# A change to a kernel

A Trainium2 kernel in raw Bass. Each change is traced through the code before it is run; then its result is given, and at the end why.

## The inputs

From the reference program:

~~~python
D_MODEL = 1024
BATCH = 1
SEQ = 256
DEPTH = 2
N_Q_HEADS = 8
N_KV_HEADS = 2
HEAD_DIM = 64
Q_GROUP = N_Q_HEADS // N_KV_HEADS
WINDOW = 128
BLOCK = 128
ROPE_THETA = 500000.0
ROT_DIM = HEAD_DIM // 4
ATTN_WIDTH = N_Q_HEADS * HEAD_DIM
KV_WIDTH = N_KV_HEADS * HEAD_DIM
NEG_INF = -1e30
CONV_WIDTH = D_MODEL // 2
CONV_K = 3
SSM_WIDTH = D_MODEL // 2
SSM_GROUP = 16
SSM_GROUPS = SSM_WIDTH // SSM_GROUP
SSM_STATE = 64
DT_MIN = 1e-3
DT_MAX = 1e-1
N_BRANCH = 3
GATE_WIDTH = N_BRANCH * D_MODEL
FFN_HIDDEN = -(-8 * D_MODEL // (3 * 256)) * 256
NORM_EPS = 1e-6
IN_SIZES = (ATTN_WIDTH, KV_WIDTH, KV_WIDTH, CONV_WIDTH, CONV_WIDTH, CONV_WIDTH, SSM_WIDTH, GATE_WIDTH)
IN_COLS = sum(IN_SIZES)
IN_SPLITS = tuple(int(v) for v in np.cumsum(IN_SIZES)[:-1])
EPS = 1e-6
CHUNK = 128
RET_HEADS = 4
RET_DK = 256
RET_DV = 512
RET_QK = RET_HEADS * RET_DK
RET_V = RET_HEADS * RET_DV
ROPE_BASE = 10000.0
SSD_INNER = 2 * D_MODEL
SSD_HEADDIM = 64
SSD_GROUPS = 4
SSD_STATE = 128
def setup_inputs(seed=0):
    out = dict(first_inputs(seed))
    for name, value in second_inputs(seed + 1).items():
        if name != "x":
            out[name + "_2"] = value
    return out
def setup_inputs(seed=0):
    import zlib
    import numpy as np
    out = dict(_drawn_inputs(seed))
    spreads = {}
    factors = {'b_gate': 5.222,
     'attn_sinks': 2.931,
     'ssm_a_re': 8.0,
     'ssm_b_re': 3.067,
     'ssm_b_im': 3.123,
     'ssm_c_re': 3.103,
     'ssm_c_im': 3.126,
     'conv_b_2': 2.879,
     'd_skip_2': 5.741,
     'ssd_norm_w_2': 3.835,
     'norm_ffn_w_2': 2.796,
     'final_norm_w_2': 2.89}
    for name, (base, spread) in spreads.items():
        noise = np.random.default_rng([zlib.crc32(name.encode()), seed]).standard_normal(out[name].shape)
        drawn = base * np.exp(spread * noise) if base else spread * noise
        out[name] = __import__('jax').numpy.asarray(drawn.astype(out[name].dtype))
    for name, factor in factors.items():
        out[name] = (out[name] * factor).astype(out[name].dtype)
    return out
~~~

## The kernel

This version passes the check below. Parts that the changes do not touch are left out, as marked.

~~~python
from contextlib import ExitStack
import concourse.bass as bass
from concourse import mybir
ALU = mybir.AluOpType
ACT = mybir.ActivationFunctionType
AX_X = mybir.AxisListType.X
F32 = mybir.dt.float32
F32R = mybir.dt.float32r
BF16 = mybir.dt.bfloat16
P = 128
T = 256
D = 1024
KD = D // P
DEPTH = 2
# ... lines 15 to 24 left out
SCORE_BANKS = 0, 1, 2
ROPE_BANKS = 2, 3, 0
N1 = 512 // P
STEP = 4
CH = T // STEP
PAIRS = 16
PC = 32
# ... lines 32 to 42 left out
SH, SP_, SG = 32, 64, 4
# ... lines 44 to 46 left out
P1 = {}
# ... lines 48 to 51 left out
    P1[_name] = (_at, _at + _n)
# ... lines 53 to 64 left out
for _name, _n in (("ones_d", P), ("ones_i", P), ("ident", P), ("g_mid", KD), ("g_final", KD),
                  ("rope_c", T), ("rope_s", T), ("rope_r", P), ("mask", TRI)):
# ... lines 67 to 83 left out
def raw_end(n):
    return V0 if n == 0 else U0
ORDER1 = (
    {
# ... lines 88 to 90 left out
        7: (("prep_d",), ("rope", 2)),
        9: (("scaled",),),
        10: (("rope_mul", 0),),
        12: (("out_table",),),
# ... lines 95 to 112 stand in the diff
        33: (("scores", 1), ("scores", 2)),
        34: (("mask", 1),),
        35: (("mask", 2), ("scores", 3), ("mask", 3), ("scores", 4)),
# ... lines 116 to 132 stand in the diff
        3: (("scaled",), ("h", 0), ("h", 1), ("h", 2), ("h", 3), ("lows",)),
# ... lines 134 to 149 stand in the diff
        25: (("rot", 3), ("scan",)),
        27: (("scores", 0), ("scores", 1)),
# ... lines 152 to 160 stand in the diff
        44: (("pv_lo", 0), ("pt", 1)),
        45: (("gelu_lo",), ("pt_copy", 1)),
        46: (("pv", 0), ("pv", 1), ("pv_copy", 0), ("pv_lo", 1)),
        47: (("pt", 2), ("pt", 3), ("pt_copy", 2), ("pt_copy", 3)),
        48: (("pv", 2), ("pv", 3), ("pv_copy", 1), ("pt", 4), ("pt", 5), ("pt_copy", 4), ("pt_copy", 5)),
        49: (("pv", 4), ("pv", 5), ("pt", 6), ("pt_copy", 6), ("pt", 7), ("pt_copy", 7), ("pv_lo", 2),
            ("pv_copy", 2)),
        50: (("pv_lo", 3), ("pv", 6), ("pv", 7), ("pv_copy", 3)),
# ... lines 169 to 220 left out
    after = {0: ("mean",), 1: ("roots",), 2: ("tok",), 3: ("h", 0), 4: ("h", 1), 5: ("h", 2), 6: ("h", 3), 7: ("lows",),
             8: ("plain",), 9: ("moved",), 10: ("dt",), 11: ("dt_copy",), 12: ("dt_rows",), 13: ("softplus",)}
# ... lines 223 to 260 left out
P_N = max(P1_N, P2_N)
C1_FIRST = C1["rope_c"][0]
def hybrid_kernel(nc, weights, x_t, p_d, c1_d, c2_d, decay_d, out_t):
    with ExitStack() as ctx:
        top = [16512]
        def place(name, shape, dtype=F32, at=None, lead=0):
            n = 4
            for v in shape[1:]:
                n *= v
            n += 4 * lead
            if at is None:
                at = top[0]
                top[0] += -(-n // 32) * 32
            assert at + n <= nc.sbuf_usable_end, (name, at + n)
            if lead:
                flat = nc.alloc_sbuf_tensor_at(name, [shape[0], n // 4], dtype, offset=at)
                return flat[:, lead:].rearrange("p (a b) -> p a b", a=shape[1])
            return nc.alloc_sbuf_tensor_at(name, shape, dtype, offset=at)
# ... lines 279 to 300 left out
        p_at = top[0]
        p1 = place("p1", [P, P_N])
        fac = place("fac", [P, 2 * STEP, PAIRS])
        arena = top[0]
        def in_arena(name, at, shape, dtype=F32, lead=0):
            return place(name, shape, dtype, arena + at, lead)
# ... lines 307 to 315 left out
        u = in_arena("u", 24576, [P, N1, STEP, CH])
# ... lines 317 to 320 left out
        tm = in_arena("tm", 55296, [P, 2, PAIRS * CH])
        xst = in_arena("xst", 63488, [P, 2, PAIRS, CH])
        cab = in_arena("cab", 71680, [P, 2, PAIRS, PC])
        turn = in_arena("turn", 75776, [P, 2, PAIRS, CH])
        decay = in_arena("decay", 83968, [P, PAIRS, CH])
        probt = in_arena("probt", 88064, [P, 2, TRI])
        vt = in_arena("vt", 88064, [P, T])
# ... lines 328 to 337 left out
        glu = in_arena("glu", 51200, [P, 2, 2 * T])
        yv = in_arena("yv", 34816, [P, N1, T])
        yv_hi = in_arena("yv_hi", 38912, [P, N1, T], F32R)
# ... lines 341 to 347 stand in the diff
        tiny = in_arena("tiny", 50240, [P, 32, PAIRS])
        sqm = in_arena("sqm", 88064, [P, KD, T])
        r1 = in_arena("r1", 96256, [P, T])
        m2 = in_arena("m2", 97280, [P, T])
        soft = place("soft", [P, 10, 2, HEADS], at=work_at + 4160)
# ... lines 353 to 387 left out
        def par1(name, a=0, b=None):
            lo, hi = P1[name]
            return p1[:, lo + a:hi if b is None else lo + b]
        def par2(name, a=0, b=None):
            lo, hi = P2[name]
# ... lines 393 to 399 left out
        def sem(name):
            return ctx.enter_context(nc.semaphore(name))
# ... lines 402 to 431 left out
        params = sem("params")
# ... lines 433 to 450 left out
        dve_step = sem("dve_step")
        dve_step2 = sem("dve_step2")
        a_prep = sem("a_prep")
        v_prep = sem("v_prep")
# ... lines 455 to 470 stand in the diff
        a_gelu = sem("a_gelu")
        v_yb = sem("v_yb")
        a_yshi = sem("a_yshi")
# ... lines 474 to 535 left out
        class Layer:
            def __init__(self, second, n):
                self.n = n
                self.slab = n * S2 + DEPTH * S1 if second else n * S1
                self.four = n * (T2 // 4) + DEPTH * (T1 // 4) if second else n * (T1 // 4)
                self.split = n + (DEPTH if second else 0)
                self.norm = 2 * self.split
                self.ffn = n * FF + (DEPTH * FF if second else 0)
        def wait_used(eng, at, i):
            eng.wait_ge(used, at.slab + (i + 1 + RING))
# ... lines 546 to 553 left out
        class Later:
            def __init__(self, at, it, slabs, tiles, ffn=0):
                self.n, self.norm, self.split, self.it = at.n, at.norm, at.split, it
                self.slab = at.slab + it * slabs
                self.four = at.four + it * (tiles // 4)
                self.ffn = at.ffn + it * ffn
        @block.sync
        def _(sp):
# ... lines 562 to 572 left out
            sp.dma_start(p1[:, 0:RATES], p_d[0, :, 0:RATES]).then_inc(vectors_in, 16)
            sp.dma_start(p1[:, RATES + 3 * PAIRS:], p_d[0, :, RATES + 3 * PAIRS:]).then_inc(params, 16)
# ... lines 575 to 592 left out
        def _(pool):
            nc.gpsimd.memset(zpad[:, :], 0.0).then_inc(pad_ok, 1)
            def square(at, b):
# ... lines 596 to 598 left out
                nc.gpsimd.tensor_tensor(sqz[:, b % 4, :], xs[:, b, :], xs[:, b, :], ALU.mult).then_inc(p_zsq, 1)
            def squares_sum(at, g):
                pool.wait_ge(p_zsq, at.n * 16 + (4 * g + 4))
                nc.gpsimd.tensor_tensor(sqz[:, 0:2, :], sqz[:, 0:2, :], sqz[:, 2:4, :], ALU.add).then_inc(p_zpair, 1)
                pool.wait_ge(p_zpair, at.n * 4 + (g + 1))
# ... lines 604 to 609 stand in the diff
                    for b in range(4 * g, 4 * g + 4):
                        square(at, b)
                    squares_sum(at, g)
        @block.tensor
        def _(pe):
# ... lines 615 to 636 left out
            def products(at, i, dst, col, width, ks, hi, lo, first=True, last=True, need=None):
# ... lines 638 to 684 left out
            def slab_k8(at, i, t, need=None, hi=h_hi, lo=h_lo):
                weights_of(at, i)
                bank(at, t)
                products(at, i, acc[t % 4][:, 0:T], 0, P, range(KD), hi, lo, need=need).then_inc(used, 1)
# ... lines 689 to 701 left out
            def slab_k4(at, i, t, hi, lo, need=None):
                weights_of(at, i)
                bank(at, t)
                part_k4(at, i, t, range(4), hi, lo, need).then_inc(used, 1)
# ... lines 706 to 720 left out
            def slabs_long(at, i, t, n, blocks, hi, lo, need=None):
                bank(at, t)
                for m in range(n):
# ... lines 724 to 727 left out
                    products(at, i + m, acc[t % 4][:, 0:T], 0, P, ks, hi, lo, m == 0, m == n - 1, need).then_inc(used, 1)
# ... lines 729 to 759 left out
                def act_ready(k):
                    pe.wait_ge(ff_lo, at.ffn + (k + 1))
                for n in range(KD):
                    slabs_long(at, so + 3 * n, to + n, 3, FF, f_hi, f_lo, act_ready if n == 0 else None)
# ... lines 764 to 770 stand in the diff
                        pe.wait_ge(a_v, at.n + 1)
                    else:
                        pe.wait_ge(v_rope, at.n * 5 + (3, 0, 4, 5)[g])
                else:
                    pe.wait_ge(a_bt, at.n * 8 + (g - 3))
                for k in range(4):
                    last = nc.tensor.transpose(mid[g % 4][:, k * P:(k + 1) * P],
                                               bs[part][:, first + k, :, :].rearrange("p i c -> p (i c)"), con1("ident"))
                last.then_inc(pe_tr, 1)
            def s5_lag(at):
                pe.wait_ge(a_bt, at.n * 8 + 5)
                if at.n == 0:
                    pe.wait_ge(v_prep, 3)
                for pair in range(PAIRS):
                    for i in range(1, STEP):
                        dst = mid[0][PC * i:PC * i + PC, pair * PC:(pair + 1) * PC]
                        mm(dst, bs[0][:, pair, i, :], cab[:, 0, pair, :], start=True, stop=False, tile_position=(0, PC * i))
                        last = mm(dst, bs[1][:, pair, i, :], cab[:, 1, pair, :], start=False, stop=True,
                                  tile_position=(0, PC * i))
                last.then_inc(pe_lag, 1)
            def s5_in(at, j):
# ... lines 792 to 797 left out
                for part in range(2):
                    for blk in range(N1):
                        cols = slice((part * N1 + blk) * CH, (part * N1 + blk + 1) * CH)
                        for c in range(4):
                            rows = slice(PC * c, PC * c + PC)
                            last = mm(mid[q][rows, cols], bt[:, part, 4 * blk + q, rows], u4[:, blk, q, 0:CH], start=True, stop=True,
                                      tile_position=(0, PC * c))
# ... lines 805 to 811 stand in the diff
                    for j in range(STEP):
                        for q in range(4):
                            pair = blk * 4 + q
                            at_col = (blk % 2) * T + j * CH
                            dst = mid[2 + blk // 2][PC * q:PC * q + PC, at_col:at_col + CH]
                            if j:
                                mm(dst, lag[:, pair, j - 1, :], u4[:, blk, q, 1:CH + 1], start=True, stop=False,
                                   tile_position=(0, PC * q))
                            re, im = (ce[part][:, pair, j - 1, :] if j else cab[:, part, pair, :] for part in range(2))
                            mm(dst, re, xst[:, 0, pair, :], start=j == 0, stop=False, tile_position=(0, PC * q))
                            last = mm(dst, im, xst[:, 1, pair, :], start=False, stop=True, tile_position=(0, PC * q))
# ... lines 823 to 833 left out
            def value_rows(at):
                wait_out(pe, at, V0)
                for r in range(2):
                    last = nc.tensor.transpose(mid[1][:, r * P:(r + 1) * P], vt[:, r * P:(r + 1) * P], con1("ident"))
                last.then_inc(pe_v, 1)
            def scores(at, h):
# ... lines 840 to 1113 left out
        def _(act):
# ... lines 1115 to 1161 left out
            def ffn(at, second):
# ... lines 1163 to 1179 left out
                if at.split + 1 < 2 * DEPTH:
                    act.dma_start(p1[:, :], p_d[at.split + 1, :, :]).then_inc(params, 16)
# ... lines 1182 to 1187 left out
                elif at.split + 1 < 2 * DEPTH:
                    act.wait_ge(params, 16 * (at.split + 2))
# ... lines 1190 to 1198 left out
                if at.split + 1 == 2 * DEPTH:
                    ln_exp()
                residual(at, second, KD - 1)
                if at.split + 1 < 2 * DEPTH:
# ... lines 1203 to 1205 left out
            def prep_c(at):
                act.wait_ge(v_prep, at.n * 3 + 1)
                nc.scalar.activation(tiny[:, 2, :], tiny[:, 1, :], ACT.Exp).then_inc(a_prep, 1)
                act.wait_ge(v_prep, at.n * 3 + 2)
                nc.scalar.activation(tiny[:, 26, :], tiny[:, 5, :], ACT.Sin).then_inc(a_prep, 1)
                nc.scalar.activation(tiny[:, 27, :], tiny[:, 6, :], ACT.Sin, bias=HALF_PI).then_inc(a_prep, 1)
            def power_zero(at):
                for part, name in enumerate(("b_re", "b_im")):
                    nc.scalar.copy(bs[part][:, :, STEP - 1, :],
                                   par1(name).rearrange("p (a c) -> p a c", a=PAIRS)).then_inc(a_power, 1)
            def spread(at, q):
# ... lines 1217 to 1220 left out
                for j in range(STEP):
                    r, k = (j - 1, 1) if j else (STEP - 1, 0)
                    last = nc.scalar.copy(u4[PC * r:PC * r + PC, :, q, k:k + CH], u[PC * q:PC * q + PC, :, j, :])
                last.then_inc(a_u4, 1)
            def turned_copy(at, g):
                part, first = g // 4, 4 * (g % 4)
# ... lines 1227 to 1233 stand in the diff
                                          mid[0][PC * row:PC * row + PC, :].rearrange("p (a c) -> p a c", a=PAIRS))
                last.then_inc(a_lag, 1)
            def softmax(at):
# ... lines 1237 to 1243 left out
            def gelu(at):
                nc.scalar.preload_act_table(ACT.Gelu_apprx_tanh)
                for blk in range(N1):
                    act.wait_ge(v_yb, at.n * N1 + (blk + 1))
                    nc.scalar.activation(ysg[:, blk, :].rearrange("p (k j) -> p k j", j=STEP),
# ... lines 1249 to 1301 left out
            act.dma_start(p1[:, RATES:RATES + 3 * PAIRS], p_d[0, :, RATES:RATES + 3 * PAIRS]).then_inc(rates_in, 16)
# ... lines 1303 to 1383 left out
            def roots(at, lo, hi):
                which = 0 if lo == 0 else 1
                ln_exp()
                act.wait_ge(v_rm, at.n * 4 + hi)
                nc.scalar.activation(rr[:, lo:hi, :], ms[:, lo:hi, :], ACT.Ln).then_inc(a_log2, 1)
                act.wait_ge(a_log2, at.n * 2 + (which + 1))
                nc.scalar.activation(rr[:, lo:hi, :], rr[:, lo:hi, :], ACT.Exp, scale=-0.5).then_inc(a_root2, 1)
# ... lines 1391 to 1504 left out
        def _(dve):
            tt, ts, stt = nc.vector.tensor_tensor, nc.vector.tensor_scalar, nc.vector.scalar_tensor_tensor
            copy = nc.vector.tensor_copy
            ADD, SUB, MUL, MAX, MIN = ALU.add, ALU.subtract, ALU.mult, ALU.max, ALU.min
            class Steps:
                def __init__(self):
                    self.n = 0
                    self.turned_back = self.scanned = None
                def next(self):
                    self.n += 1
                    return self.n
            def split(at, i):
                slot = i % RING
                dve.wait_ge(hi_done, at.slab + (i + 1))
                tt(w_lo[:, slot, :], w_raw[:, slot, :], w_hi[:, slot, :].bitcast(F32), SUB).then_inc(lo_v, 1)
            def gained(at, second, b):
# ... lines 1521 to 1523 left out
                stt(g_lo[:, b, :], x[:, b, :], gain, g_hi[:, b, :].bitcast(F32), MUL, SUB).then_inc(gain_lo, 1)
# ... lines 1525 to 1537 left out
            def scaled_first(j):
                a = slice(2 * j, 2 * j + 2)
                tt(work[:, a, :], xd[:, a, :], rinv[:, :].unsqueeze(1).to_broadcast([P, 2, T]), MUL).then_inc(hf_ok, 1)
            def low_h(at, j):
                dve.wait_ge(hhi_ok, at.split * 4 + (j + 1))
                a = slice(2 * j, 2 * j + 2)
                tt(h_lo[:, a, :], work[:, a, :], h_hi[:, a, :].bitcast(F32), SUB).then_inc(h_ok, 1)
            def raw(split_n, gain, b):
                dve.wait_ge(start_hi, split_n * KD + (b + 1))
                stt(g_lo[:, b, :], x[:, b, :], gain[:, b:b + 1], g_hi[:, b, :].bitcast(F32), MUL, SUB).then_inc(start_lo, 1)
# ... lines 1548 to 1603 left out
            def ffn(at, second, own=None):
# ... lines 1605 to 1610 left out
                def pair(now, first):
                    for b in range(2):
# ... lines 1613 to 1630 left out
                        tt(f_lo[:, k, :], f_prod[:, b:b + 1, :], f_hi[:, k, :].bitcast(F32), SUB).then_inc(ff_lo, 1)
# ... lines 1632 to 1634 left out
                if at.split + 1 < 2 * DEPTH:
                    dve.wait_ge(params, 16 * (at.split + 2))
                if at.split + 1 == DEPTH:
                    tt(gain2[:, :], p1[:, 0:KD], con1("g_mid"), MUL).then_inc(v_gain2, 1)
# ... lines 1639 to 1661 left out
            def prep(at, own):
                a_re, a_im = par1("a_re"), par1("a_im")
                dve.wait_ge(a_prep, at.n * 4 + 1)
                tt(tiny[:, 1, :], a_re, tiny[:, 0, :], MUL).then_inc(v_prep, 1)
# ... lines 1666 to 1678 left out
                stt(tiny[:, 6, :], tiny[:, 5, :], -1.0, tiny[:, 5, :], MUL, MIN).then_inc(v_prep, 1)
            def prep_c(at, own):
# ... lines 1681 to 1683 left out
                l_re, l_im = fac[:, 0, :], fac[:, 1, :]
# ... lines 1685 to 1698 left out
                tt(tiny[:, 12, :], l_re, l_im, MUL).then_inc(dve_step, 1)
                dve.wait_ge(dve_step, own.next())
            def prep_d(at, own):
                a_re, a_im = par1("a_re"), par1("a_im")
                l_re, l_im = fac[:, 0, :], fac[:, 1, :]
                l2_re, l2_im = fac[:, 2, :], fac[:, 3, :]
                nc.vector.memset(decay[:, :, 0:1], 0.0)
                copy(decay[:, :, 1:CH], tiny[:, 9, :].unsqueeze(2).to_broadcast([P, PAIRS, CH - 1]))
# ... lines 1707 to 1709 left out
                tt(l2_re, tiny[:, 10, :], tiny[:, 11, :], SUB)
                tt(l2_im, tiny[:, 12, :], tiny[:, 12, :], ADD).then_inc(dve_step, 1)
                dve.wait_ge(dve_step, own.next())
                tt(turn[:, 0, :, 0], tiny[:, 3, :], tiny[:, 4, :], SUB)
                tt(turn[:, 1, :, 0], tiny[:, 5, :], tiny[:, 5, :], ADD)
                tt(tiny[:, 6, :], l2_re, l_re, MUL)
                tt(tiny[:, 7, :], l2_im, l_im, MUL)
                tt(tiny[:, 8, :], l2_re, l_im, MUL)
                tt(tiny[:, 9, :], l2_im, l_re, MUL)
# ... lines 1719 to 1722 left out
                tt(fac[:, 4, :], tiny[:, 6, :], tiny[:, 7, :], SUB)
                tt(fac[:, 5, :], tiny[:, 8, :], tiny[:, 9, :], ADD)
                tt(fac[:, 6, :], tiny[:, 10, :], tiny[:, 11, :], SUB)
                tt(fac[:, 7, :], tiny[:, 12, :], tiny[:, 12, :], ADD)
# ... lines 1727 to 1733 stand in the diff
                tt(tiny[:, 21, :], tiny[:, 15, :], a_im, MUL).then_inc(dve_step, 1)
                dve.wait_ge(dve_step, own.next())
                tt(tiny[:, 22, :], tiny[:, 18, :], tiny[:, 19, :], ADD)
                tt(tiny[:, 23, :], tiny[:, 20, :], tiny[:, 21, :], SUB).then_inc(dve_step, 1)
# ... lines 1738 to 1741 left out
            def out_table(at, own):
                c_re = par1("c_re").rearrange("p (a c) -> p a c", a=PAIRS)
                c_im = par1("c_im").rearrange("p (a c) -> p a c", a=PAIRS)
                f_re = tiny[:, 24, :].unsqueeze(2).to_broadcast([P, PAIRS, PC])
                f_im = tiny[:, 25, :].unsqueeze(2).to_broadcast([P, PAIRS, PC])
                t0 = ptmp[:, 0, 0:PAIRS * PC].rearrange("p (a c) -> p a c", a=PAIRS)
                t1 = ptmp[:, 1, 0:PAIRS * PC].rearrange("p (a c) -> p a c", a=PAIRS)
                tt(cab[:, 0, :, :], c_re, f_re, MUL)
                tt(t0, c_im, f_im, MUL)
                tt(cab[:, 1, :, :], c_re, f_im, MUL)
                tt(t1, c_im, f_re, MUL).then_inc(dve_step, 1)
                dve.wait_ge(dve_step, own.next())
                tt(cab[:, 0, :, :], cab[:, 0, :, :], t0, SUB)
                stt(cab[:, 1, :, :], cab[:, 1, :, :], -1.0, t1, MUL, SUB).then_inc(v_prep, 1)
            def double(at, own, k):
                n = 1 << k
                if k == 0:
                    dve.wait_ge(v_prep, at.n * 3 + 3)
                old, new = turn[:, :, :, 0:n], turn[:, :, :, n:2 * n]
                cos_n, sin_n = (turn[:, part, :, n - 1:n].unsqueeze(1).to_broadcast([P, 2, PAIRS, n]) for part in range(2))
                t = ptmp[:, :, 0:PAIRS * n].rearrange("p r (a c) -> p r a c", a=PAIRS)
                tt(new, old, cos_n, MUL)
                tt(t, old, sin_n, MUL).then_inc(dve_step, 1)
                dve.wait_ge(dve_step, own.next())
# ... lines 1766 to 1799 stand in the diff
                tt(prob[:, 6, 0:T], con1("rope_s"), rinv[:, :], MUL).then_inc(dve_step, 1)
                dve.wait_ge(dve_step, own.next())
            def rope(at, own, b):
# ... lines 1803 to 1806 left out
                dve.wait_ge(dve_step, own.next())
                tt(qk[:, b, :], qk[:, b, :], prob[:, b, 0:T], ADD).then_inc(v_rope, 1)
            def rot(at, own, j):
# ... lines 1810 to 1815 stand in the diff
                t = tm[:, :, :].rearrange("p r (b q c) -> p r b q c", q=4, c=CH)[:, :, :, q, :]
                tt(z, bu, cos, MUL)
                tt(t, bu, sin, MUL).then_inc(v_rot, 1)
# ... lines 1819 to 1822 left out
                tt(flat[0], flat[0], tm[:, 1, :], ADD)
                tt(flat[1], flat[1], tm[:, 0, :], SUB).then_inc(dve_step, 1)
# ... lines 1825 to 1833 left out
            def turn_states(at, own):
                dve.wait_ge(dve_step, own.scanned)
                cos, sin = turn[:, 0, :, :], turn[:, 1, :, :]
                t0, t1 = (tm[:, part, :].rearrange("p (a c) -> p a c", a=PAIRS) for part in range(2))
# ... lines 1838 to 1842 left out
                tt(xst[:, 0, :, :], xst[:, 0, :, :], t0, SUB)
                tt(xst[:, 1, :, :], xst[:, 1, :, :], t1, ADD).then_inc(v_x, 1)
                dve.wait_ge(v_x, at.n + 1)
# ... lines 1846 to 1852 left out
            def scores(at, h):
                dve.wait_ge(pe_s, at.n * 8 + (h + 1))
                bank, mask = mid[SCORE_BANKS[h % 3]], con1("mask")
# ... lines 1856 to 1859 left out
            def maxima(at, own):
# ... lines 1861 to 1864 left out
                tt(soft[:, 4, :, :], sinks, soft[:, 1, :, :], SUB).then_inc(v_max, 1)
            def normalize(at, own):
# ... lines 1867 to 1869 left out
                nc.vector.reciprocal(soft[:, 8, :, :], soft[:, 7, :, :]).then_inc(dve_step, 1)
# ... lines 1871 to 1875 left out
            def attended(at, a):
                dve.wait_ge(a_ohi, at.n * 4 + (a + 1))
                tt(o_lo[:, a, :], mid[0][:, 0:T], o_hi[:, a, :].bitcast(F32), SUB).then_inc(v_olo, 1)
            def gelu(at):
                for blk in range(N1):
                    dve.wait_ge(a_yshi, at.n * N1 + (blk + 1))
                    tt(ys_lo[:, blk, :], ysg[:, blk, :], ys_hi[:, blk, :].bitcast(F32), SUB).then_inc(v_yslo, 1)
            def conv_lo(at, b):
                dve.wait_ge(a_chi, at.n * 4 + (b + 1))
                tt(cv_lo[:, b, :], cy[:, b % 2, :], cv_hi[:, b, :].bitcast(F32), SUB).then_inc(v_clo, 1)
            def glu_low(at, n):
                mine = slice(2 * n, 2 * n + 2)
                dve.wait_ge(a_yvhi, at.n * 2 + (n + 1))
                tt(yv_lo[:, mine, :], yv[:, mine, :], yv_hi[:, mine, :].bitcast(F32), SUB).then_inc(v_yvlo, 1)
            def mixed_low(at, n):
                mine = slice(2 * n, 2 * n + 2)
                dve.wait_ge(a_mhi, at.n * 4 + (n + 1))
                tt(h_lo[:, mine, :], work[:, mine, :], h_hi[:, mine, :].bitcast(F32), SUB).then_inc(v_mlo, 1)
            def first_slab(at, own, i):
# ... lines 1895 to 1897 left out
                if U0 <= i < raw_end(at.n):
                    wait_used(dve, at, i)
                    tt(u[:, i - U0, :, :].rearrange("p j k -> p k j"), bank[:, 0:T].rearrange("p (k j) -> p k j", j=STEP),
                       rinv[:, :].rearrange("p (k j) -> p k j", j=STEP), MUL).then_inc(out[i % 4], 1)
# ... lines 1902 to 1931 left out
                elif AO0 <= i < MX0:
                    n, g = (i - AO0, 0) if i < SO0 else (i - SO0, 16)
                    mine = slice(2 * n, 2 * n + 2)
# ... lines 1935 to 1939 left out
                    add = branch[:, n % 2, :].rearrange("p (b t) -> p b t", b=2)
# ... lines 1941 to 1943 left out
                    if g == 0:
                        wait_out(dve, at, CO0 + n)
                        tt(work[:, mine, :], work[:, mine, :], add, ADD).then_inc(dve_step, 1)
                        dve.wait_ge(dve_step, own.next())
                    else:
                        tt(work[:, mine, :], work[:, mine, :], add, ADD).then_inc(v_mg, 1)
                elif GL0 <= i < AO0:
                    n = i - GL0
                    mine = slice(2 * n, 2 * n + 2)
# ... lines 1953 to 1955 left out
                    tt(yv[:, mine, :], ysg[:, mine, :], glu[:, n, :].rearrange("p (b t) -> p b t", b=2), MUL).then_inc(v_yv, 1)
# ... lines 1957 to 1974 left out
            for j in range(4):
# ... lines 1976 to 1980 left out
                tt(g_lo[:, 2 * j:2 * j + 2, :], xd[:, 2 * j:2 * j + 2, :], g_hi[:, 2 * j:2 * j + 2, :].bitcast(F32),
                   SUB).then_inc(start_lo, 2)
# ... lines 1983 to 1988 left out
            for n in range(DEPTH):
                at = Layer(False, n)
                for task in tasks1(n):
# ... lines 1992 to 1996 left out
                    elif task[0] == "h":
                        if at.n:
                            scaled_x(at, p1[:, 0:KD], work, task[1])
# ... lines 2000 to 2007 left out
                        scaled_tables(own)
                    elif task[0] == "prep_d":
                        prep_d(at, own)
# ... lines 2011 to 2024 stand in the diff
                        rot(at, own, task[1])
                    elif task[0] == "turn":
                        turn_states(at, own)
# ... lines 2028 to 2031 left out
                    elif task[0] == "mask":
                        scores(at, task[1])
                    elif task[0] == "maxima":
                        maxima(at, own)
                    elif task[0] == "normalize":
                        normalize(at, own)
                    elif task[0] == "gelu_lo":
                        gelu(at)
                    elif task[0] == "pv_lo":
# ... lines 2041 to 2071 left out
            def dt(at, own):
                dve.wait_ge(pe_dt, at.n * 3 + 2)
                tt(dts[:, 0, :, :], mid[0][:, 0:2 * SH].rearrange("p (r h) -> p r h", r=2),
                   par2("dt_b").unsqueeze(1).to_broadcast([P, 2, SH]), ADD).then_inc(dve_step2, 1)
# ... lines 2076 to 2081 left out
                nc.vector.reciprocal(s2, s).then_inc(dve_step2, 1)
# ... lines 2083 to 2100 left out
            def dt_sums(at):
# ... lines 2102 to 2105 left out
                lo = sums[SH:2 * SH, :]
                tt(lo, mid[0][SH:2 * SH, P:P + T], lo.bitcast(F32), SUB).then_inc(v_dt, 1)
# ... lines 2108 to 2128 left out
            def roots(at, own, lo, hi):
                dve.wait_ge(a_root2, at.n * 2 + (1 if lo == 0 else 2))
# ... lines 2131 to 2163 left out
            def z_low(at, j):
                blk = Z_ORDER[j]
                dve.wait_ge(a_shi, at.n * 16 + (j + 1))
                tt(s_lo[:, blk, :], pr[:, j % 2, :], s_hi[:, blk, :].bitcast(F32), SUB).then_inc(v_slo, 1)
# ... lines 2168 to 2170 left out
            def low_r(at, b):
                dve.wait_ge(a_rhi, at.n * 16 + (b + 1))
                tt(r_lo[:, b, :], pr[:, b % 2, :], r_hi[:, b, :].bitcast(F32), SUB).then_inc(v_flo, 1)
            def second_slab(at, own, i):
# ... lines 2175 to 2201 left out
                elif SO_S + KD <= i < WO_S:
                    n, part = (i - SO_S - KD) // 2, (i - SO_S) % 2
                    if part == 1:
# ... lines 2205 to 2215 left out
                        tt(m_lo[:, n, :], work[:, n, :], m_hi[:, n, :].bitcast(F32), SUB).then_inc(v_mlo2, 1)
# ... lines 2217 to 2225 left out
            for n in range(DEPTH):
                at = Layer(True, n)
                for task in tasks2():
# ... lines 2229 to 2244 left out
                    elif task[0] == "lows":
# ... lines 2246 to 2248 left out
                        tt(wdt_lo[:, :, :], par2("w_dt").rearrange("p (k h) -> p k h", k=KD), wdt_hi[:, :, :].bitcast(F32),
                           SUB).then_inc(v_dt, 1)
# ... lines 2251 to 2290 left out
            for j in range(4):
                pair = slice(2 * j, 2 * j + 2)
                tt(work[:, pair, :], xg[:, pair, :], rinv[:, :].unsqueeze(1).to_broadcast([P, 2, T]), MUL).then_inc(hf_ok, 1)
def kernel(x, norm_mix, w_in, b_gate, attn_sinks, w_attn_o, conv_w, w_conv_o, ssm_a_re, ssm_a_im, ssm_b_re, ssm_b_im,
# ... lines 2295 to 2327 left out
    at = 0
    def push(part):
        nonlocal at
        part = part.reshape(-1, P, SLAB)
# ... lines 2332 to 2336 left out
    for n in range(DEPTH):
# ... lines 2338 to 2354 left out
        def put(name, value):
            lo, hi = P1[name]
# ... lines 2357 to 2378 left out
    for n in range(DEPTH):
# ... lines 2380 to 2385 left out
        for part in (xbc, g, z):
# ... lines 2387 to 2396 left out
        def put2(name, value):
            lo, hi = P2[name]
# ... lines 2399 to 2409 left out
    def put_c1(name, value):
        lo, hi = C1[name]
# ... lines 2412 to 2426 left out
    turn = np.zeros((P, P), f32)
# ... lines 2428 to 2457 left out
~~~

## The check

Each version is built for the chip and then run in the instruction-level simulator with its race detector on. The run must end, and the outputs must be finite and agree with the reference within bounds. A version can fail by a data race, a semaphore race, a deadlock, NaN or inf, wrong values, a read of memory that it has not written, or a refusal by the build. The simulator fills memory that was never written with NaN and refuses most reads of bytes that still belong to an earlier tile. The race detector takes semaphore waits and drains, with what follows from them, as order. Queue order serves between TensorE's matmuls and transposes, except in the row-tile case below; on another engine it does not order a compute instruction's write after an earlier compute instruction's read, whatever the distance. It also counts as data races, when nothing orders them, two engines on one PSUM bank and 32-partition quadrant, reads included; two matmuls from different row tiles of one tiling mode into one bank and quadrant; and two Pool instructions in which different Q7 cores both read or both write the same 16 partitions, the cores being counted from each operand's start partition. A wait on an engine's compute instruction covers its earlier compute instructions. Most reads of SBUF or PSUM bytes last written under another tensor's name are refused, padding included.

## Change 1, to the kernel above

~~~diff
--- before.py
+++ after.py
@@ -95,18 +95,14 @@
         14: (("power", 0),),
         15: (("rope", 3), ("rope_mul", 1)),
         17: (("rope", 4),),
-        18: (("double", 0), ("double", 1)),
         19: (("rope_mul", 2),),
-        21: (("vt",), ("vt_copy",), ("power", 1)),
+        21: (("vt",), ("vt_copy",)),
         22: (("rope_mul", 3), ("rope_mul", 4)),
         23: (("spread", 0),),
-        24: (("power", 2),),
-        26: (("power", 3), ("spread", 1), ("spread", 2), ("spread", 3)),
-        27: (("double", 2),),
-        28: (("tr", 0), ("tr", 1), ("tr", 2), ("tr", 3), ("tr", 4), ("double", 3), ("double", 4), ("tr", 5),
-            ("tr", 6), ("tr", 7), ("tr_copy", 0), ("tr_copy", 1), ("tr_copy", 2), ("tr_copy", 3), ("tr_copy", 4),
-            ("tr_copy", 5), ("tr_copy", 6), ("lag",), ("bu", 0), ("tr_copy", 7), ("lag_zero",), ("lag_copy", 0),
-            ("lag_copy", 1), ("double", 5), ("lag_copy", 2)),
+        26: (("spread", 1), ("spread", 2), ("spread", 3)),
+        28: (("tr", 0), ("tr", 1), ("tr", 2), ("tr", 3), ("tr", 4), ("tr", 5), ("tr", 6), ("tr", 7),
+            ("tr_copy", 0), ("tr_copy", 1), ("tr_copy", 2), ("tr_copy", 3), ("tr_copy", 4), ("tr_copy", 5),
+            ("tr_copy", 6), ("lag",), ("bu", 0), ("tr_copy", 7), ("lag_copy", 0), ("lag_copy", 1), ("lag_copy", 2)),
         29: (("bu", 1), ("rot", 0), ("bu", 2), ("bu", 3), ("rot", 1)),
         30: (("rot", 2), ("rot", 3)),
         31: (("scores", 0), ("mask", 0), ("scan",)),
@@ -116,17 +112,16 @@
         36: (("mask", 4), ("turn",), ("scores", 5)),
         38: (("scores", 6), ("scores", 7), ("mask", 5)),
         39: (("mask", 6), ("mask", 7)),
-        40: (("out_power", 1), ("maxima",)),
-        41: (("out_power", 2),),
-        42: (("out_power", 3), ("softmax",), ("normalize",)),
+        40: (("maxima",),),
+        42: (("softmax",), ("normalize",)),
         45: (("cx",), ("ssm_y",), ("gelu",), ("pt", 0)),
         46: (("pt", 1), ("pt_copy", 0), ("pt_copy", 1)),
         47: (("pv_lo", 0),),
         48: (("pv", 0), ("pv", 1), ("pt", 2), ("pt", 3), ("pv_copy", 0), ("pt_copy", 2)),
-        49: (("pv", 2), ("pt_copy", 3), ("gelu_lo",), ("pv_lo", 1), ("pv", 3), ("pt", 4), ("pv_copy", 1), ("pt", 5),
-            ("pt_copy", 4), ("pt_copy", 5), ("pv_lo", 2)),
-        50: (("pv", 4), ("pv", 5), ("pt", 6), ("pv_copy", 2), ("pt_copy", 6), ("pt", 7), ("pt_copy", 7), ("pv", 6),
-            ("pv", 7), ("pv_copy", 3), ("pv_lo", 3)),
+        49: (("pv", 2), ("pt_copy", 3), ("gelu_lo",), ("pv_lo", 1), ("pv", 3), ("pt", 4), ("pv_copy", 1),
+            ("pt", 5), ("pt_copy", 4), ("pt_copy", 5), ("pv_lo", 2)),
+        50: (("pv", 4), ("pv", 5), ("pt", 6), ("pv_copy", 2), ("pt_copy", 6), ("pt", 7), ("pt_copy", 7),
+            ("pv", 6), ("pv", 7), ("pv_copy", 3), ("pv_lo", 3)),
     },
     {
         1: (("mean",), ("roots",)),
@@ -134,16 +129,14 @@
         4: (("rope", 0), ("rope_mul", 0), ("rope", 1)),
         5: (("power", 0), ("rope_mul", 1)),
         7: (("rope", 2), ("rope", 3)),
-        8: (("rope_mul", 2), ("power", 1)),
+        8: (("rope_mul", 2),),
         9: (("rope_mul", 3), ("spread", 0), ("rope", 4)),
         10: (("rope_mul", 4), ("vt",), ("vt_copy",)),
-        11: (("spread", 1), ("power", 2)),
-        13: (("power", 3),),
+        11: (("spread", 1),),
         16: (("tr", 0), ("tr", 1), ("tr", 2), ("tr_copy", 0)),
         17: (("tr_copy", 1),),
         18: (("tr_copy", 2), ("tr", 3), ("tr_copy", 3), ("tr", 4), ("tr_copy", 4), ("tr", 5), ("tr_copy", 5)),
-        20: (("tr", 6), ("tr", 7), ("lag",), ("spread", 2), ("spread", 3), ("tr_copy", 6), ("tr_copy", 7),
-            ("lag_zero",)),
+        20: (("tr", 6), ("tr", 7), ("lag",), ("spread", 2), ("spread", 3), ("tr_copy", 6), ("tr_copy", 7)),
         21: (("bu", 0), ("bu", 1), ("rot", 0), ("lag_copy", 0), ("lag_copy", 1), ("lag_copy", 2)),
         22: (("bu", 2), ("rot", 1), ("bu", 3)),
         23: (("rot", 2),),
@@ -152,9 +145,9 @@
         29: (("scores", 2), ("turn",)),
         32: (("mask", 0), ("mask", 1), ("mask", 2)),
         33: (("scores", 3), ("mask", 3), ("scores", 4)),
-        34: (("out_power", 1), ("mask", 4)),
-        36: (("out_power", 2), ("scores", 5), ("scores", 6), ("mask", 5)),
-        37: (("out_power", 3), ("mask", 6), ("scores", 7), ("mask", 7), ("maxima",)),
+        34: (("mask", 4),),
+        36: (("scores", 5), ("scores", 6), ("mask", 5)),
+        37: (("mask", 6), ("scores", 7), ("mask", 7), ("maxima",)),
         40: (("cx",), ("softmax",), ("normalize",)),
         42: (("ssm_y",),),
         43: (("pt", 0), ("gelu",), ("pt_copy", 0)),
@@ -341,7 +334,8 @@
         yv_lo = in_arena("yv_lo", 43008, [P, N1, T], F32R)
         bt = in_arena("bt", 55296, [P, 2, PAIRS, P])
         bs = [in_arena("bs_re", 16384, [P, PAIRS, STEP, PC]), in_arena("bs_im", 91136, [P, PAIRS, STEP, PC])]
-        lag = in_arena("lag", 91136, [P, PAIRS, STEP, PC])
+        lag = place("lag", [P, PAIRS, STEP - 1, PC], at=p_at + 4 * P1["b_re"][0])
+        assert PAIRS * (STEP - 1) * PC <= P1["c_re"][1] - P1["b_re"][0] and P1["c_re"][0] == P1["b_re"][0] + 2 * PAIRS * PC
         ce = [in_arena("ce_re", 47104, [P, PAIRS, STEP, PC]), in_arena("ce_im", 75776, [P, PAIRS, STEP, PC])]
         u4 = place("u4", [P, N1, 4, CH + 1], at=work_at)
         ptmp = in_arena("ptmp", 46144, [P, 2, PAIRS * PC])
@@ -455,16 +449,19 @@
         pe_rope = sem("pe_rope")
         v_rope = sem("v_rope")
         pe_bu = sem("pe_bu")
-        v_power = sem("v_power")
+        p_power = sem("p_power")
+        v_fac = sem("v_fac")
+        p_step = sem("p_step")
         a_power = sem("a_power")
         a_u4 = sem("a_u4")
         pe_tr = sem("pe_tr")
         a_bt = sem("a_bt")
         pe_lag = sem("pe_lag")
-        v_lag = sem("v_lag")
+        p_lag = sem("p_lag")
         v_u4 = sem("v_u4")
         a_lag = sem("a_lag")
-        v_ce = sem("v_ce")
+        p_ce = sem("p_ce")
+        p_turn = sem("p_turn")
         v_rot = sem("v_rot")
         v_x = sem("v_x")
         pe_y = sem("pe_y")
@@ -604,6 +601,70 @@
                 if g:
                     pool.wait_ge(pe_zm, at.n * 4 + g)
                 nc.gpsimd.tensor_tensor(zq[:, :], sqz[:, 0, :], sqz[:, 1, :], ALU.add).then_inc(p_zsum, 1)
+            class Products:
+                def __init__(self):
+                    self.n = 0
+                def next(self):
+                    self.n += 1
+                    return self.n
+            mine = Products()
+            times = nc.gpsimd.tensor_tensor
+            def power(at, p):
+                i = STEP - 1 - p
+                l_re, l_im = (fac[:, 2 * (p - 1) + part, :].unsqueeze(1).unsqueeze(3).to_broadcast([P, 2, PAIRS, PC])
+                              for part in range(2))
+                lo, hi = P1["b_re"][0], P1["b_im"][1]
+                b = p1[:, lo:hi].rearrange("p (r a c) -> p r a c", r=2, a=PAIRS)
+                by_re, by_im = (tm[:, k, :].rearrange("p (r a c) -> p r a c", r=2, a=PAIRS) for k in range(2))
+                times(by_re, b, l_re, ALU.mult)
+                times(by_im, b, l_im, ALU.mult).then_inc(p_step, 1)
+                pool.wait_ge(p_step, mine.next())
+                times(bs[0][:, :, i, :], by_re[:, 0, :, :], by_im[:, 1, :, :], ALU.subtract)
+                times(bs[1][:, :, i, :], by_re[:, 1, :, :], by_im[:, 0, :, :], ALU.add).then_inc(p_power, 1)
+                pool.wait_ge(p_power, at.n * 3 + p)
+            def powers(at):
+                if at.n == 0:
+                    pool.wait_ge(params, 16)
+                pool.wait_ge(v_fac, at.n + 1)
+                wait_used(pool, at, raw_end(at.n) - 1)
+                for p in range(1, STEP):
+                    power(at, p)
+            def lag_zero(at):
+                pool.wait_ge(a_power, at.n * 2 + 2)
+                pool.wait_ge(v_prep, at.n * 3 + 3)
+                nc.gpsimd.memset(lag[:, :, :, :], 0.0).then_inc(p_lag, 1)
+            def double(at, k):
+                n = 1 << k
+                old, new = turn[:, :, :, 0:n], turn[:, :, :, n:2 * n]
+                cos_n, sin_n = (turn[:, part, :, n - 1:n].unsqueeze(1).to_broadcast([P, 2, PAIRS, n]) for part in range(2))
+                t = ptmp[:, :, 0:PAIRS * n].rearrange("p r (a c) -> p r a c", a=PAIRS)
+                times(new, old, cos_n, ALU.mult)
+                times(t, old, sin_n, ALU.mult).then_inc(p_step, 1)
+                pool.wait_ge(p_step, mine.next())
+                times(new[:, 0, :, :], new[:, 0, :, :], t[:, 1, :, :], ALU.subtract)
+                times(new[:, 1, :, :], new[:, 1, :, :], t[:, 0, :, :], ALU.add).then_inc(p_turn, 1)
+                pool.wait_ge(p_turn, k + 1)
+            def out_power(at, j):
+                l_re, l_im = (fac[:, 2 * (j - 1) + part, :].unsqueeze(1).unsqueeze(3).to_broadcast([P, 2, PAIRS, PC])
+                              for part in range(2))
+                by_re, by_im = (tm[:, k, :].rearrange("p (r a c) -> p r a c", r=2, a=PAIRS) for k in range(2))
+                if j == 1:
+                    pool.wait_ge(v_x, at.n + 1)
+                times(by_re, cab[:, :, :, :], l_re, ALU.mult)
+                times(by_im, cab[:, :, :, :], l_im, ALU.mult).then_inc(p_step, 1)
+                pool.wait_ge(p_step, mine.next())
+                times(ce[0][:, :, j - 1, :], by_re[:, 0, :, :], by_im[:, 1, :, :], ALU.add)
+                times(ce[1][:, :, j - 1, :], by_re[:, 1, :, :], by_im[:, 0, :, :], ALU.subtract).then_inc(p_ce, 1)
+                pool.wait_ge(p_ce, at.n * 3 + j)
+            for n in range(DEPTH):
+                at = Layer(False, n)
+                powers(at)
+                lag_zero(at)
+                if n == 0:
+                    for k in range(6):
+                        double(at, k)
+                for j in range(1, STEP):
+                    out_power(at, j)
             for n in range(DEPTH):
                 at = Layer(True, n)
                 for g in range(SG):
@@ -764,7 +825,7 @@
             def s5_turned(at, g):
                 part, first = g // 4, 4 * (g % 4)
                 if g == 0:
-                    pe.wait_ge(v_power, at.n * 3 + 3)
+                    pe.wait_ge(p_power, at.n * 3 + 3)
                     pe.wait_ge(a_power, at.n * 2 + 2)
                 if g < 4:
                     if g == 1:
@@ -805,7 +866,7 @@
                 last.then_inc(pe_bu, 1)
             def s5_out(at):
                 pe.wait_ge(v_x, at.n + 1)
-                pe.wait_ge(v_ce, at.n * 3 + 3)
+                pe.wait_ge(p_ce, at.n * 3 + 3)
                 pe.wait_ge(v_mask, at.n * 8 + 6)
                 pe.wait_ge(a_lag, at.n * 3 + 3)
                 for blk in range(N1):
@@ -1227,7 +1288,9 @@
                 act.wait_ge(pe_tr, at.n * 8 + (g + 1))
                 nc.scalar.copy(bt[:, part, first:first + 4, :].rearrange("p a s -> p (a s)"), mid[g % 4][:, :]).then_inc(a_bt, 1)
             def lag_copy(at, j):
-                act.wait_ge(v_lag, at.n + 1)
+                if j == 0:
+                    act.wait_ge(p_lag, at.n + 1)
+                    act.wait_ge(pe_lag, at.n + 1)
                 for i in range(j + 1):
                     row = STEP - 1 - (j - i)
                     last = nc.scalar.copy(lag[PC * i:PC * i + PC, :, j, :],
@@ -1727,7 +1790,7 @@
                 ts(tiny[:, 15, :], l_re, -1.0, None, ADD)
                 tt(tiny[:, 16, :], tiny[:, 13, :], tiny[:, 14, :], ADD).then_inc(dve_step, 1)
                 dve.wait_ge(dve_step, own.next())
-                nc.vector.reciprocal(tiny[:, 17, :], tiny[:, 16, :])
+                nc.vector.reciprocal(tiny[:, 17, :], tiny[:, 16, :]).then_inc(v_fac, 1)
                 tt(tiny[:, 18, :], tiny[:, 15, :], a_re, MUL)
                 tt(tiny[:, 19, :], l_im, a_im, MUL)
                 tt(tiny[:, 20, :], l_im, a_re, MUL)
@@ -1766,34 +1829,6 @@
                 tt(new[:, 0, :, :], new[:, 0, :, :], t[:, 1, :, :], SUB)
                 tt(new[:, 1, :, :], new[:, 1, :, :], t[:, 0, :, :], ADD).then_inc(dve_step, 1)
                 dve.wait_ge(dve_step, own.next())
-            def power(at, own, p):
-                i = STEP - 1 - p
-                if p == 1:
-                    wait_used(dve, at, raw_end(at.n) - 1)
-                l_re, l_im = (fac[:, 2 * (p - 1) + part, :].unsqueeze(1).unsqueeze(3).to_broadcast([P, 2, PAIRS, PC])
-                              for part in range(2))
-                lo, hi = P1["b_re"][0], P1["b_im"][1]
-                b = p1[:, lo:hi].rearrange("p (r a c) -> p r a c", r=2, a=PAIRS)
-                by_re, by_im = (tm[:, k, :].rearrange("p (r a c) -> p r a c", r=2, a=PAIRS) for k in range(2))
-                tt(by_re, b, l_re, MUL)
-                tt(by_im, b, l_im, MUL).then_inc(dve_step, 1)
-                dve.wait_ge(dve_step, own.next())
-                tt(bs[0][:, :, i, :], by_re[:, 0, :, :], by_im[:, 1, :, :], SUB)
-                tt(bs[1][:, :, i, :], by_re[:, 1, :, :], by_im[:, 0, :, :], ADD).then_inc(v_power, 1)
-                dve.wait_ge(v_power, at.n * 3 + p)
-            def lag_zero(at):
-                dve.wait_ge(pe_lag, at.n + 1)
-                nc.vector.memset(lag[:, :, 0:STEP - 1, :], 0.0).then_inc(v_lag, 1)
-            def out_power(at, own, j):
-                l_re, l_im = (fac[:, 2 * (j - 1) + part, :].unsqueeze(1).unsqueeze(3).to_broadcast([P, 2, PAIRS, PC])
-                              for part in range(2))
-                by_re, by_im = (tm[:, k, :].rearrange("p (r a c) -> p r a c", r=2, a=PAIRS) for k in range(2))
-                tt(by_re, cab[:, :, :, :], l_re, MUL)
-                tt(by_im, cab[:, :, :, :], l_im, MUL).then_inc(dve_step, 1)
-                dve.wait_ge(dve_step, own.next())
-                tt(ce[0][:, :, j - 1, :], by_re[:, 0, :, :], by_im[:, 1, :, :], ADD)
-                tt(ce[1][:, :, j - 1, :], by_re[:, 1, :, :], by_im[:, 0, :, :], SUB).then_inc(v_ce, 1)
-                dve.wait_ge(v_ce, at.n * 3 + j)
             def scaled_tables(own):
                 dve.wait_ge(tables_in, 16)
                 tt(prob[:, 5, 0:T], con1("rope_c"), rinv[:, :], MUL)
@@ -1810,6 +1845,8 @@
                 q = BU_ORDER[j]
                 dve.wait_ge(pe_bu, at.n * 4 + 4)
                 bu = mid[q][:, :].rearrange("p (r b c) -> p r b c", r=2, b=N1)
+                if at.n == 0 and j == 0:
+                    dve.wait_ge(p_turn, 6)
                 cos, sin = (turn[:, part, :, :].rearrange("p (b q) c -> p b q c", q=4)[:, :, q, :].unsqueeze(1)
                             .to_broadcast([P, 2, N1, CH]) for part in range(2))
                 z = zs[:, :, :, :].rearrange("p r (b q) c -> p r b q c", q=4)[:, :, :, q, :]
@@ -2011,14 +2048,6 @@
                     elif task[0] == "out_table":
                         dve.wait_ge(params, 16)
                         out_table(at, own)
-                    elif task[0] == "double":
-                        double(at, own, task[1])
-                    elif task[0] == "power" and task[1]:
-                        power(at, own, task[1])
-                    elif task[0] == "lag_zero":
-                        lag_zero(at)
-                    elif task[0] == "out_power":
-                        out_power(at, own, task[1])
                     elif task[0] == "rope_mul":
                         rope(at, own, task[1])
                     elif task[0] == "rot":
~~~

### Trace

**Step 1, the hunks in order.**
- ORDER1[0] and ORDER1[1]: `power` 1 to 3, `lag_zero` and `out_power` leave both lists, and `double` leaves ORDER1[0]. `("power", 0)` stays for ACT.
- `lag` moves from arena 91136 to the bytes of p1 from `b_re` on, as [P, 16, 3, 32].
- Semaphores: `p_power`, `p_lag`, `p_ce` replace the v_ ones; `v_fac`, `p_step`, `p_turn` are new.
- Pool block: `powers`, `lag_zero`, six `double` (layer 0 only) and `out_power`, using fac, p1, tm, bs, turn, ptmp, cab, ce.
- PE: `s5_turned` waits p_power, `s5_out` waits p_ce.
- ACT: `lag_copy(0)` waits p_lag and pe_lag.
- DVE: the reciprocal in `prep_d` increments v_fac; `power`, `lag_zero` and `out_power` go, with their dispatch and that of `double`; `rot` waits p_turn 6 in layer 0.

**Step 2, does lag fit?** 16\*3\*32 = 1536 floats. b_re, b_im and c_re hold 512 each, 1536 in all, so the first clause of the assert holds with equality. The second needs c_re right behind b_im. The P1 name list is left out; `power` already views b_re and b_im as one adjacent pair. The offset is a multiple of 4 bytes, which an fp32 operand needs.

**Step 3, who still needs the bytes that the lag memset destroys?** Readers of b are Pool's `power` and ACT's `power_zero`; the reader of c_re is DVE's `out_table`. Pool waits `p_power` at n\*3+p after each power, so its own reads are complete. `a_power, at.n * 2 + 2` is 2, then 4, covering both ACT copies. `v_prep, at.n * 3 + 3` is 3, then 6, reached by the last instruction of `out_table`. All three are closed by printed waits.

**Step 4, lag reads and the reload.** ACT waits `p_lag` n+1 before its copies, and `pe_lag` n+1 for mid[0], which formerly came through DVE. Copies 1 and 2 follow copy 0 on ACT and in both lists. PE waits `a_lag` n\*3+3, so the Pool zeros and the ACT copies are both visible under the name lag. The next `act.dma_start(p1[:, :] ...)` rewrites all of p1 under the name p1 in ACT's ffn, downstream of the S5 output. Layer 1 therefore reads b and c_re as p1 data again.

**Step 5, is fac ready when v_fac fires?** fac 4 to 7 are written before the `dve_step` increment on `tiny[:, 16, :]`; DVE waits for that, and then the reciprocal increments v_fac. The wait covers the earlier instructions. Counts are 1 and 2 if `prep_d` runs once per layer; the layer 1 call is in lines left out. For layer 1 Pool has no params wait, but DVE waits `params, 16 * (at.split + 2)` in ffn ahead of the layer 1 preparation, so v_fac 2 carries that order.

**Step 6, Pool's own hazards.** Power p=1: i=2, two products, p_step 1, wait 1; then bs[0], bs[1], p_power 1, wait 1. Power 2 reuses tm only after that wait. p=3 writes i=0. Slot i=3 is ACT's. The doubles follow: k=0 has n=1 and p_step 4; k=3 has n=8 and p_step 7; k=5 has n=32 and p_step 9, p_turn 6. Each waits before t and new are reused. `out_power` takes p_step 10 to 12 in layer 0. Layer 1 adds three powers and three outputs, 13 to 18, and `mine` continues without reset. All operands start at partition 0 and span 128, so each Q7 core stays within its own partitions.

**Step 7, operand rules.** The Trainium skill's GPSIMD page bars PSUM, and every operand here is SBUF. The two-input add, subtract and multiply forms have the patterns DVE used.

**Step 8, turn and ptmp in layer 0.** `prep_d` seeds turn column 0, and `out_table` uses ptmp. Both precede v_prep 3, which Pool has waited for in `lag_zero` before any double. DVE reads turn first in `rot(0)`, behind `p_turn` 6. Pool does not need rot to reach p_turn, so there is no cycle. Layer 1 prints no double in its list, while DVE's `double` survives in the text; its caller is in left-out ffn lines, unchanged.

**Step 9, tm against bt and xst.** tm covers 55296 to 63488 and bt 55296 to 71680. ACT writes bt after pe_tr, PE's first transpose waits `p_power` n\*3+3, and Pool's tm reads are finished by then. DVE's rot writes tm after `pe_bu` n\*4+4. Pool writes tm again after `v_x` n+1, the last instruction of the turning, so DVE's reads are covered.

**Step 10, ce.** ce_im at 75776 lies on turn, ce_re at 47104 on ptmp and tiny. Turn's last reader is `turn_states`, before v_x. ptmp and tiny belong to earlier DVE and ACT preparation, also before v_x. PE waits p_ce 3, then 6. The removed v_ce wait also ordered PE behind some DVE masks; `v_mask, at.n * 8 + 6` still protects mid[2], since h=5 is its last score head (6 and 7 take banks 0 and 1). mid[3] is protected by v_x, as rot is its last reader.

**Step 11, early start in layer 1.** Could Pool write bs_im (91136 to 99328) while someone still reads sqm, r1 (96256) or m2 (97280)? v_fac 2 comes from the preceding ffn; after it Pool waits `wait_used(pool, at, raw_end(at.n) - 1)`. PE's mean at slot 1 is covered if it precedes slab U0-1. Readers of r1 and m2 on ACT or DVE are left out, and so is U0. No printed line shows a race. The question stays open as the main risk. In layer 0 v_fac 1 covers DVE through the reciprocal in `prep_d`.

**Step 12, progress.** Pool needs v_fac, used, a_power, v_prep, then v_x. None of those depends on a later Pool step: v_x needs p_power, p_lag or p_turn, all issued earlier. DVE removed matching increments and `own.next()` calls together.

**Step 13, weighing.** The riskiest new access is the Pool memset of lag over live p1 parameters, closed by `pool.wait_ge(v_prep, at.n * 3 + 3)` with the a_power wait. What remains is a possible data race on bs_im in layer 1, resting on unseen lines. The forecast is that the version will pass, with a data race as the likeliest alternative.

Verdict before the run: it passes the check (chance of passing: 66 in 100).

### Result

The version passed the check.

## Why change 1 passed

A near version failed with a data race:

~~~text
RaceCondition: Single-core race (core 0)
WRITE(bt_101) without proper synchronization with prior op READ(tm_80) which is Pool instruction #43, but this WRITE is only synchronized with Pool instructions through #18.
Prior Instruction I-287 :  PL TensorTensor out=[dt.float32@turn_83_set+1056:[[2048, 128], [64, 16], [1, 32]]] in=[dt.float32@turn_83_set+1056:[[2048, 128], [64, 16], [1, 32]], dt.float32@tm_80_set:[[2048, 128], [1, 512]]] op=AluOpType.add  update:S[p_turn]++1
Current Instruction I-16608 : ACT TensorCopy wait:S[pe_tr]>=1 out=[dt.float32@bt_101_set:[[4096, 128], [1, 512]]] in=[dt.float32@mid0_set:[[512, 128], [1, 512]]]  update:S[a_bt]++1
~~~

From that version to this one:

~~~diff
--- before.py
+++ after.py
@@ -638,5 +638,5 @@
                 old, new = turn[:, :, :, 0:n], turn[:, :, :, n:2 * n]
                 cos_n, sin_n = (turn[:, part, :, n - 1:n].unsqueeze(1).to_broadcast([P, 2, PAIRS, n]) for part in range(2))
-                t = tm[:, 0, 0:2 * PAIRS * n].rearrange("p (r a c) -> p r a c", r=2, a=PAIRS)
+                t = ptmp[:, :, 0:PAIRS * n].rearrange("p r (a c) -> p r a c", a=PAIRS)
                 times(new, old, cos_n, ALU.mult)
                 times(t, old, sin_n, ALU.mult).then_inc(p_step, 1)
~~~

The fragile place is the scratch of Pool's six `double` calls. `s5_turned` lets PE start on `pe.wait_ge(p_power, at.n * 3 + 3)`, and ACT's `turned_copy` then writes `bt` after `pe_tr`. In program order the doubles come after `powers` and `lag_zero`, so `p_power` 3 says nothing about them. `tm` spans arena 55296 to 63488, inside `bt` (55296 to 71680).

The near version kept `t` in `tm`. Its message names the pair: the Pool add writing `turn+1056`, with rows of 32 (1056 = 1024 + 32, so k=5), reads `tm`, while ACT's write of `bt` on `pe_tr` ≥ 1 is ordered only behind Pool #18.

Here `t = ptmp[:, :, 0:PAIRS * n]` puts the scratch at 46144 to 50240, clear of `bt`; at k=5 it fills 2 × 512 floats exactly. The earlier printed user, `out_table`, is finished by `pool.wait_ge(v_prep, at.n * 3 + 3)` in `lag_zero`. `ce_re`, from 47104, overlaps it, but Pool writes that itself after `pool.wait_ge(p_turn, k + 1)`. `rot(0)` waits `p_turn` 6 before it reads `turn`. The deciding rule comes from the check and the message: a wait on an engine's compute instruction covers its earlier compute instructions, never later ones.

On a chip. No chip run of this version is shown, and a pass in the simulator leaves that open.

The trace in hindsight. The forecast was right. Step 9 reached the decisive pair, `tm` against `bt`: it closes because Pool's only `tm` reads before `out_power` are in `power`, though the step never says that the doubles' use of `ptmp` is what makes this so. Steps 6 and 8 cover that scratch. A false statement: step 10, "ptmp and tiny belong to earlier DVE and ACT preparation"; in layer 0 Pool's doubles use `ptmp` too, closed by the `p_turn` waits on the same engine. The recounted `p_step` values (4, 7, 9, 10 to 12, 13 to 18) and byte ranges hold. Step 11's "v_fac 2 comes from the preceding ffn" and step 5's layer 1 order rested on left-out lines. The pass settles the `bs_im` doubt for the simulator only.

To carry over. When work moves to another engine behind an existing semaphore, check each later instruction of that engine for scratch that overlaps the buffer the semaphore releases; a wait on `p_power` covers only what Pool issued up to that increment.
